# A change to a kernel

A Trainium2 kernel in raw Bass. Each change is traced through the code before it is run; then its result is given, and at the end why.

## The inputs

From the reference program:

~~~python
D_MODEL = 1024
BATCH = 1
SEQ = 2048
DEPTH = 1
CHUNK = 64
D_MIX = D_MODEL
HEAD_DIM = 64
NORM_EPS = 1e-6
RWKV_WIDTH = D_MIX // 2
RWKV_HEADS = RWKV_WIDTH // HEAD_DIM
DECAY_LORA = 32
ICLR_LORA = 32
GATE_LORA = 96
RWKV_COLS = 3 * RWKV_WIDTH + DECAY_LORA + ICLR_LORA + GATE_LORA
GN_EPS = 64e-5
ATT_WIDTH = D_MIX - RWKV_WIDTH
ATT_Q_HEADS = ATT_WIDTH // HEAD_DIM
ATT_KV_HEADS = 2
ATT_GROUP = ATT_Q_HEADS // ATT_KV_HEADS
WINDOW = 128
WINDOW_CHUNKS = WINDOW // CHUNK
KEY_BAND = WINDOW_CHUNKS * CHUNK
ATT_COLS = (ATT_Q_HEADS + 2 * ATT_KV_HEADS) * HEAD_DIM
IN_COLS = RWKV_COLS + ATT_COLS
REL_BUCKETS = 32
REL_MAX_DIST = 128
NEG_INF = -1e30
N_GROUPS = 4
EXPERTS_PER_GROUP = 8
N_EXPERTS = N_GROUPS * EXPERTS_PER_GROUP
TOP_K = 2
D_EXPERT = D_MODEL // 2
ROW_BLOCK = 128
kernel_name = "hybrid_rwkv7_swa_sink_hmoe_block"
~~~

The reference program's inputs, by name, type and shape:

~~~text
x: float32 [1, 2048, 1024]
c: float32 [1, 1024]
ada_w: float32 [1, 1024, 6144]
ada_b: float32 [1, 6144]
norm1_g: float32 [1, 1024]
w_in: float32 [1, 1024, 2464]
rwkv_shift_mix: float32 [1, 1696]
rwkv_w0: float32 [1, 512]
rwkv_w2: float32 [1, 32, 512]
rwkv_a0: float32 [1, 512]
rwkv_a2: float32 [1, 32, 512]
rwkv_g2: float32 [1, 96, 512]
rwkv_k_k: float32 [1, 512]
rwkv_k_a: float32 [1, 512]
rwkv_r_k: float32 [1, 8, 64]
rwkv_ln_w: float32 [1, 512]
rwkv_ln_b: float32 [1, 512]
q_norm_g: float32 [1, 64]
k_norm_g: float32 [1, 64]
attn_sinks: float32 [1, 8]
rel_bias: float32 [32, 8]
w_out: float32 [1, 1024, 1024]
norm2_g: float32 [1, 1024]
router_grp_w: float32 [1, 1024, 4]
router_grp_b: float32 [1, 4]
router_exp_w: float32 [1, 1024, 32]
router_exp_b: float32 [1, 32]
exp_w1: float32 [1, 32, 1024, 512]
exp_w3: float32 [1, 32, 1024, 512]
exp_w2: float32 [1, 32, 512, 1024]
~~~

## The kernel

This version passes the check below. Parts that the changes do not touch are left out, as marked.

~~~python
from contextlib import ExitStack
import numpy as np
import concourse.bass as bass
from concourse import mybir
F32 = mybir.dt.float32
I32 = mybir.dt.int32
U32 = mybir.dt.uint32
ALU = mybir.AluOpType
ACT = mybir.ActivationFunctionType
AX = mybir.AxisListType
D = 1024
T = 2048
P = 128
NT = T // P
KD = D // P
CHUNK = 64
HD = 64
C = 512
H = C // HD
# ... lines 20 to 34 left out
NG, EG, NE, FE = 4, 8, 32, 512
NR = NG + NE
LANES = 4
LR = P // LANES
# ... lines 39 to 44 left out
NLOAD = PIECES * (NE + LANES - 1)
PIECE_LOADS = (NLOAD - NLOAD // 2, NLOAD // 2)
LEVELS = (1, 2, 4, 8, 16, 32)
# ... lines 48 to 72 left out
PK = {}
# ... lines 74 to 129 left out
class Banks:
# ... lines 131 to 135 left out
        at = uses.index(use)
        if use in early:
# ... lines 138 to 141 left out
    def wait_free(self, pe, bank, use, t):
        self.sync.wait(pe, f"{self.prefix}{bank}_free", self._nth(bank, use, t))
    def full(self, ins, bank):
        ins.then_inc(self.sync[f"{self.prefix}{bank}_full"], 1)
    def wait_full(self, eng, bank, use, t):
        if isinstance(t, int) and t < 0:
            return
        self.sync.wait(eng, f"{self.prefix}{bank}_full", self._nth(bank, use, t) + 1)
    def free(self, ins, bank):
        ins.then_inc(self.sync[f"{self.prefix}{bank}_free"], 1)
    def wait_read(self, eng, bank, use, t):
        if isinstance(t, int) and t < 0:
            return
        self.sync.wait(eng, f"{self.prefix}{bank}_free", self._nth(bank, use, t) + 1)
class Arena:
    def __init__(self, tensor, at=0):
        self.tensor, self.at = tensor, at
# ... lines 159 to 162 left out
def split(ap, a):
    return ap.rearrange("p (a b) -> p a b", a=a)
# ... lines 165 to 167 left out
def setup(nc, S, ps, V, ins, dram):
# ... lines 169 to 173 left out
    own = CHUNK - 1
    with nc.Block() as block:
# ... lines 176 to 196 left out
        def _(act):
# ... lines 198 to 200 left out
            act.dma_start(V["rows"], ins["rows"].to_broadcast([P, NROWS])).then_inc(S["params"], 16)
# ... lines 202 to 207 left out
            act.activation(V["bias_sb"][0:QH, :], ps[0][0:QH, 0:RELS], ACT.Copy).then_inc(S["bias_copied"], 1)
# ... lines 209 to 215 left out
            for dst, lo, hi in ((V["bias_first"][0:64], 0, 64), (V["bias_v"][0:64, :, 64:128], 64, 128),
                                (V["bias_v"][64:128, :, 64:192], 0, 128)):
                act.dma_start(dst, by_query[:, :, own + lo:own + hi]).then_inc(S["bias_in"], 16)
# ... lines 219 to 278 left out
        mm = pe.matmul(out[:, 4 * i:4 * i + 4], rows[:, P * i:P * i + P], every32[:, 0:4], start=True, stop=True)
    return mm
def add_cols(dve, V, n, sums):
    name, at = MOD_COLS[n]
# ... lines 283 to 285 left out
def load_pack(eng, S, W, dram, n, b):
    eng.dma_start(W[f"pk{b}"], dram["mid"][bass.ds(n, 1)].rearrange("a p n -> (a p) n")).then_inc(S[f"pack{b}"], 16)
def pass1(nc, S, ps, V, W, ins, dram, nt):
    B = Banks(S, "a", USES1, nt, ahead=("xT", "r", "k", "v", "lora", "q", "kv"))
    bank = {b: ps[i] for b, i in BANK1.items()}
    k, col, row, pk = V["k"], V["col"], V["row"], V["pk"]
# ... lines 292 to 309 left out
    with nc.Block() as block:
        @block.sync
        def _(sp):
# ... lines 313 to 317 left out
            def store(t, b):
                S.wait(sp, "ya", t + 1)
                sp.sem_inc(S["sp_passed"], 1)
# ... lines 321 to 333 left out
        def _(pe):
# ... lines 335 to 356 left out
            def in_tok(g, name, w0, w, ks=range(KD)):
                def go(n, b):
# ... lines 359 to 363 left out
                    if ks[-1] == KD - 1:
                        B.full(mm, name)
                return go
            def turn_l(n, b):
# ... lines 368 to 370 left out
                B.full(pe.transpose(bank["C3"][0:LORA_G, P:2 * P], V["lt"][:, LORA_WA:], ident), "C3")
            def lora1(t, b):
# ... lines 373 to 380 left out
                B.full(zw, "C0")
                B.full(za, "C1")
# ... lines 383 to 385 left out
                B.full(mm, "C2")
            def nbc(t, b):
# ... lines 388 to 392 left out
                B.full(mm, "C0")
            def tok(uses):
                def go(t, b):
                    S.wait(pe, "ew3", t + 1)
                    src = {"tokA": lambda c: pk["AR_v"][:, c, 0, :], "tokB": lambda c: split(pk["BT"], 4)[:, c, :],
                           "tokK": lambda c: split(pk["KT"], 4)[:, c, :], "tokV": lambda c: V["f"][b][:, 2 * CC + c, :]}
                    for use, name in uses:
# ... lines 400 to 402 left out
                        B.full(mm, name)
# ... lines 404 to 410 left out
                    B.full(mm, "C3")
                return go
            def att2(t, b):
                S.wait(pe, "qn", t + 1)
                for name, use, n, base in (("T0", "qT", 4, 0), ("T1", "kT", 2, C)):
# ... lines 416 to 418 left out
                    B.full(mm, name)
            def att3(g):
                def go(t, b):
                    B.wait_read(pe, "T0", "qT", t)
                    B.wait_read(pe, "T1", "kT", t)
                    for i in range(4):
# ... lines 425 to 432 left out
                        if i >= 2:
                            B.full(mm, name)
                return go
            def att4(g):
                def go(t, b):
                    S.wait(pe, "probs", 2 * t + g + 1)
                    for half, name in enumerate(("T0", "T1")):
                        B.wait_free(pe, name, f"P{g}", t)
                        for i in range(2):
                            for part in range(2):
                                mm = pe.transpose(bank[name][:, 256 * i + P * part:256 * i + P * part + P],
                                                  V["Pm_v"][:, 2 * half + i, P * part:P * part + P], ident)
                        B.full(mm, name)
# ... lines 446 to 466 left out
        def _(act):
# ... lines 468 to 473 left out
            def xT(n, b):
                for half, name in enumerate(("T0", "T1")):
                    B.wait_full(act, name, "xT", n)
                    if half == 0:
                        B.wait_full(act, "A0", "q", n - 1)
                    for i in range(4):
                        c = 4 * half + i
                        a = act.activation(V["hT"][:, c, :], bank[name][:, P * i:P * i + P], ACT.Identity,
                                           scale=V["s1"][:, c:c + 1], bias=V["b1"][:, c:c + 1])
                        if i == 3:
                            B.free(a, name)
            def ev(g):
                name, index = IN_GROUPS[g]
                def go(n, b):
# ... lines 488 to 490 left out
                    if g == "lora":
                        act.activation(V["raw_v"][0:LORA_WA, 12, 1:P + 1], bank[name][0:LORA_WA, 0:P], ACT.Copy)
                        a = act.activation(V["raw_v"][0:LORA_G, 13, 1:P + 1], bank[name][0:LORA_G, P:2 * P], ACT.Copy)
                    else:
                        a = act.activation(V["raw_v"][:, 4 * index:4 * index + 4, 1:P + 1],
                                           split(bank[name][:, :], 4), ACT.Copy)
                    B.free(a, name)
                return go
            def ev_l(n, b):
                B.wait_full(act, "A1", "kv", n)
                B.wait_full(act, "C3", "lora", n - 1)
                act.activation(V["lt"], bank["A1"][:, 2 * P:KV_COLS], ACT.Copy).then_inc(S["lt"], 1)
            def ev_q(n, b):
                B.wait_full(act, "A0", "q", n)
                B.free(act.activation(V["qkv"][b][:, 0:C], bank["A0"][:, :], ACT.Copy), "A0")
            def ev_kv(n, b):
                B.wait_full(act, "A1", "kv", n)
                S.wait(act, "pv", 2 * n)
                B.free(act.activation(V["qkv"][b][:, C:768], bank["A1"][:, 0:2 * P], ACT.Copy), "A1")
# ... lines 510 to 518 left out
            def ew1(t, b):
                S.wait(act, "ew3", t)
                for name, use, out, bias in (("C0", "zw", "sw", "w0"), ("C1", "za", "sa", "a0")):
# ... lines 522 to 525 left out
                    B.free(a, name)
                S.wait(act, "stored", 16 * t)
                B.wait_full(act, "C2", "gate", t)
                B.free(act.activation(pk["gate"], bank["C2"][:, :], ACT.Copy), "C2")
# ... lines 530 to 533 left out
            def tok(use):
                def go(t, b):
                    B.wait_full(act, "T0", use, t)
                    B.free(act.activation(pk[use[3]], bank["T0"][:, :], ACT.Copy), "T0")
# ... lines 538 to 542 left out
            def att2(t, b):
                B.wait_full(act, "T0", "qT", t)
                B.free(act.activation(V["qT"], bank["T0"][:, :], ACT.Copy), "T0")
                B.wait_full(act, "T1", "kT", t)
                B.free(act.activation(V["kT_v"][:, :, 64:KEYS], split(bank["T1"][:, 0:256], 2), ACT.Copy), "T1")
            def att3(g):
                def go(t, b):
# ... lines 550 to 556 left out
                    if g == 1:
                        act.activation(V["kT_v"][:, :, 0:64], V["kT_v"][:, :, 128:192], ACT.Copy)
                        act.drain()
                return go
            def att4(g):
                def go(t, b):
                    B.wait_full(act, "T0", f"P{g}", t)
                    S.wait(act, "pv", 2 * t + g)
                    B.free(act.activation(V["PT"][:, 0:2, :], split(bank["T0"][:, :], 2), ACT.Copy), "T0")
# ... lines 566 to 601 left out
        def _(dve):
# ... lines 603 to 621 left out
            def att1(t, b):
                S.wait(dve, "sqk", t + 1)
                dve.tensor_reduce(V["ms10"], split(V["sqk"], 10), AX.X, ALU.add)
# ... lines 625 to 641 left out
            def ew2(t, b):
# ... lines 643 to 645 left out
                B.free(dve.tensor_scalar(V["sq"], bank["C0"][:, :], 1e-24, None, ALU.max), "C0")
                dve.drain()
                dve.reciprocal(V["sq"], V["sq"])
            def ew3(t, b):
# ... lines 650 to 660 left out
                Pb, AR = V["Pb_v"], pk["AR_v"]
                q4 = lambda ap: ap.rearrange("p c (q n) -> p c q n", q=2)
                dve.tensor_tensor(q4(AR[:, :, 0, :]), V["kk"].rearrange("p (c q n) -> p c q n", c=CC, q=2),
                                  Pb[:, :, 0:64].rearrange("p (c q) n -> p c q n", q=2), ALU.mult)
                dve.tensor_tensor(q4(AR[:, :, 1, :]), q4(f[:, 0:CC, :]),
                                  Pb[:, :, 1:65].rearrange("p (c q) n -> p c q n", q=2), ALU.mult)
                dve.drain()
                dve.tensor_tensor(pk["BT"], V["bb"], V["Pinv"], ALU.mult)
                dve.tensor_tensor(pk["KT"], V["kp"], V["Pinv"], ALU.mult)
                dve.tensor_copy(pk["PC"].unsqueeze(2), Pb[:, :, 64:65]).then_inc(S["ew3"], 1)
            def tok(use):
                def go(t, b):
                    B.wait_full(dve, "T1", use, t)
                    B.free(dve.tensor_copy(pk[use[3]], bank["T1"][:, :]), "T1")
# ... lines 675 to 677 left out
                    B.free(dve.tensor_copy(pk["bon"], bank["C3"][:, 0:8]), "C3")
                return go
            def att3(g):
                def go(t, b):
                    S.wait(dve, "probs", 2 * t + g)
                    for i in (0, 1):
                        name = f"C{i}"
                        B.wait_full(dve, name, f"L{g}", t)
                        B.free(dve.scalar_tensor_tensor(V["L"][:, i:4:2, :], split(bank[name][:, 0:2 * KEYS], 2),
                                                        HD ** -0.5, V["bias_v"][:, 4 * g + i:4 * g + 4:2, :],
                                                        ALU.mult, ALU.add), name)
                    g4 = slice(4 * g, 4 * g + 4)
                    dve.drain()
                    dve.tensor_reduce(V["negm"][:, g4], V["L"], AX.X, ALU.max)
# ... lines 692 to 700 left out
            def att4(g):
                def go(t, b):
                    B.wait_full(dve, "T1", f"P{g}", t)
                    S.wait(dve, "pv", 2 * t + g)
                    B.free(dve.tensor_copy(V["PT"][:, 2:4, :], split(bank["T1"][:, :], 2)), "T1")
                return go
            def att5(t, b):
# ... lines 708 to 713 left out
                dve.tensor_tensor(split(pk["ya"], QH), split(bank["C2"][:, :], QH), per_channel(V["den"], HD), ALU.mult).then_inc(S["ya"], 1)
# ... lines 715 to 717 left out
def views(nc, ctx):
    total = 53200
    arena = ctx.enter_context(nc.sbuf_tensor("arena", [P, total], F32))
    V = {}
    a = Arena(arena)
    for name, w in (("idx", 2 * NT), ("top_w", 2 * NT), ("s2", KD), ("b2", KD), ("consts", NCONST), ("cols", NCOLS),
                    ("rows", NROWS)):
        V[name] = a.take(w)
# ... lines 726 to 729 left out
    V["row"] = lambda n: V["rows"][:, ROWS[n][0]:ROWS[n][1]]
    for name in ("s1", "b1"):
        V[name] = a.take(KD)
# ... lines 733 to 746 left out
        V[name] = a.take(w)
# ... lines 748 to 751 left out
        V[name] = a.take(w)
# ... lines 753 to 757 left out
        V[name] = a.take(w)
# ... lines 759 to 762 left out
    V["pk"] = {n: V["pk_all"][:, lo:hi] for n, (lo, hi) in PK.items()}
    V["pk"]["AR_v"] = V["pk"]["AR"].rearrange("p (c e n) -> p c e n", c=CC, e=2)
    assert a.at <= total, a.at
    s = Arena(arena, tail)
    V["ada_slots"] = [split(s.take(KD * 512), KD) for _ in range(2)]
    for name, w in (("csig", KD), ("cs", KD), ("onehot", RELS), ("bias_sb", RELS),
                    ("rel_bias", QH), ("mod0", 512), ("mod1", 512)):
        V[name] = s.take(w)
    assert s.at <= total, s.at
    V["mod"] = [V["mod0"], V["mod1"]]
    return V, arena, total
_LV = range(1, len(LEVELS))
USES2 = {"Z0": ("M", *(f"z{l}" for l in _LV), "G", "U0", "U1"),
         "Z1": ("M", *(f"z{l}" for l in _LV), "I", "U0", "U1"),
         "X0": ("M", "t0", *(f"x{l}" for l in _LV), "WT"),
         "X1": ("M", "t0", *(f"x{l}" for l in _LV), "WT", "D0", "D1"),
         "YE": ("y",), "YO": ("y",),
         "O0": ("yT", "o", "hT", "rl"), "O1": ("yT", "o", "hT")}
BANK2 = {b: i for i, b in enumerate(("O0", "O1", "Z0", "Z1", "X0", "X1", "YE", "YO"))}
def views2(V, arena, total):
    a = Arena(arena, V["base_end"])
    for name, w in (("w_out", KD * D), ("w_router", KD * NR), ("gt1", D), ("pk0", NPK), ("pk1", NPK), ("MT", 4 * CHUNK * H),
                    ("XX", 2 * C), ("Z", C), *((f"ET{l}", C) for l in _LV), ("G", C), ("U0", C),
                    ("WT", C), ("U", C), ("Stmp", C // 2), ("mu", 8), ("var", 8), ("rsy", 8), ("yc", C), ("sqy", C),
                    ("vb", C), ("yT", D), ("tmp", D), ("x1", D), ("xn2", D), ("h2T", D), ("junk2", D), ("ss2", 1),
                    ("ms2", 1), ("rs2", 1), ("g8", 8), ("m8", 8), ("i8", 8), ("gid", 1), ("ngm", 1), ("ge", 4), ("gs", 1),
                    ("ex", NE), ("eq", NE), ("off", NE), ("e8", 8), ("ei8", 8), ("dd", 1), ("de", 1), ("w0_", 1),
                    ("pre", (NT + 1) * NE), ("ada0", KD * 512), ("ada1", KD * 512), ("mod0", 512), ("mod1", 512), ("gt2", D)):
        if name == "mod0":
# ... lines 792 to 797 left out
    W = {n[1:]: v for n, v in V.items() if n[0] == "2"}
    for n in ("w_out", "w_router", "yT", "h2T"):
        W[n] = split(W[n], KD)
    for n in ("MT", "Z", *(f"ET{l}" for l in _LV)):
        W[n] = split(W[n], H)
    W["XX"] = W["XX"].rearrange("p (g o n) -> p g o n", g=2, o=2)
    W["ET"] = {l: W[f"ET{l}"] for l in _LV}
    W["ada"] = [split(W[f"ada{i}"], KD) for i in range(2)]
    W["mod"] = [W["mod0"], W["mod1"]]
    W["pk"] = []
    for b in range(2):
        pk = {n: W[f"pk{b}"][:, lo:hi] for n, (lo, hi) in PK.items()}
        pk["AR"] = pk["AR"].rearrange("p (c e n) -> p c e n", c=CC, e=2)
        W["pk"].append(pk)
    for n in ("i8", "ei8"):
        W[n] = W[n].bitcast(U32)
    return W
def pass2(nc, S, ps, V, W, ins, dram, nt):
    B = Banks(S, "b", USES2, nt, ahead=sum((USES2[b] for b in ("Z0", "Z1", "X0", "X1", "YE")), ()))
    bank = {b: ps[i] for b, i in BANK2.items()}
# ... lines 818 to 825 stand in the diff
    by_head = lambda ap: ap.rearrange("p (c e n) -> p c e n", c=CC, e=2)
    M_BANKS = (("Z0", "Z1"), ("X0", "X1"))
    MODS = len(ADA_PIECES) - MOD1
    MODS_FIRST = 2
    def once(step, at):
        return lambda n, b: step() if n == at else None
    def mods(step):
        return {f"mod{i}": once(lambda i=i: step(i), 0 if i < MODS_FIRST else 1) for i in range(MODS + 1)}
    chunk = [slice(CHUNK * q, CHUNK * q + CHUNK) for q in range(2)]
    last = len(LEVELS) - 1
    ORDER = (("Z2", 1), ("ss2", -1), ("X2", 1), ("mod2", 1), ("Z3", 1), ("norm2", -1), ("X3", 1), ("mod0", 1), ("mod3", 1),
             ("h2T", -1), ("Z4", 1), ("h2", -1), ("X4", 1), ("mod4", 1), ("route", -1), ("Z5", 1), ("gn1", 0), ("X5", 1),
             ("mod1", 1), ("mod5", 1), ("gn2", 0), ("Wg", 1), ("mod6", 1), ("Yv", 1), ("Wt", 1), ("mod7", 1),
             ("Wi", 1), ("mod8", 1), ("yT", 0), ("load", 2), ("S0a", 1), ("o0", 0), ("o1", 0), ("S0b", 1), ("pick", -1), ("o2", 0),
             ("o3", 0), ("S1a", 1), ("o4", 0), ("o5", 0), ("S1b", 1), ("Ma", 2), ("Mb", 2), ("mean", 1), ("o6", 0),
             ("o7", 0), ("o8", 0), ("o9", 0), ("o10", 0), ("o11", 0), ("o12", 0), ("o13", 0), ("o14", 0), ("o15", 0),
             ("weigh", -1), ("res0", 0), ("x2", 2), ("nrm", 1), ("Z1", 2), ("var", 1), ("res1", 0), ("X1", 2), ("sq2", 0))
# ... lines 843 to 855 left out
    with nc.Block() as block:
# ... lines 857 to 890 left out
        def _(pe):
            def wait_pack(n, b):
                S.wait(pe, f"pack{b}", 16 * (n // 2) + 16 if isinstance(n, int) else 8 * (n - b) + 16)
            def M(g):
                def go(n, b):
                    wait_pack(n, b)
                    pk = W["pk"][b]
                    for name in M_BANKS[g]:
                        B.wait_free(pe, name, "M", n)
                    pe.sem_inc(S["pe_passed"], 1)
                    for i in range(2):
                        c = 2 * g + i
                        for f, key in enumerate(("BT", "KT")):
                            for q in range(2):
# ... lines 905 to 930 stand in the diff
                        S.wait(pe, "et", 4 * n + l - 1)
                    for g in range(2):
                        if l == 1:
# ... lines 934 to 940 stand in the diff
                    for g in range(2):
# ... lines 942 to 955 stand in the diff
                    B.wait_read(pe, f"X{g}", f"x{last}", n)
                for q in range(2):
                    B.wait_free(pe, f"X{q}", "WT", n)
                pe.sem_inc(S["pe_passed"], 1)
                for c in range(CC):
# ... lines 961 to 973 stand in the diff
                    B.wait_free(pe, name, "y", n)
                pe.sem_inc(S["pe_passed"], 1)
                for c in range(CC):
                    for e, name in enumerate(("YE", "YO")):
                        for q in range(2):
                            h = 2 * c + e
                            pe.matmul(bank[name][chunk[q], hs(c)], MT[chunk[q], h, 192:256], pk["V"][chunk[q], hs(h)],
                                      start=(c == 0), stop=False, skip_group_check=True)
            def scan(q, part):
                rows = chunk[q]
                def products(n, b):
                    pk = W["pk"][b]
                    if q == 0:
                        for g in range(2):
                            B.wait_read(pe, f"X{g}", "WT", n)
                    S.wait(pe, "state", 2 * n + q)
                    for name in ("Z0", "Z1"):
                        B.wait_free(pe, name, f"U{q}", n)
                    pe.sem_inc(S["pe_passed"], 1)
                    for c in range(CC):
                        for e, name in enumerate(("Z0", "Z1")):
                            hd = slice(64 * e, 64 * e + 64)
                            mm = pe.matmul(bank[name][rows, hs(c)], W["WT"][hd, 256 * q + 64 * c:256 * q + 64 * c + 64],
                                           St[hd, c, :], start=True, stop=True)
                            if c == CC - 1:
                                B.full(mm, name)
                    for c in range(CC):
                        for e, name in enumerate(("YE", "YO")):
                            hd = slice(64 * e, 64 * e + 64)
                            mm = pe.matmul(bank[name][rows, hs(c)], pk["AR"][hd, c, 1, rows],
                                           St[hd, c, :], start=False, stop=False, skip_group_check=True)
                    if q == 1:
                        mm.then_inc(S["y_state"], 1)
                def update(n, b):
                    pk = W["pk"][b]
                    B.wait_free(pe, "X1", f"D{q}", n)
                    for e in range(2):
                        B.wait_read(pe, f"Z{e}", f"U{q}", n)
                    pe.sem_inc(S["pe_passed"], 1)
                    for c in range(CC):
                        for i, (f, rhs) in enumerate((("B", W["U"]), ("K", pk["V"]))):
                            for e in range(2):
                                h = 2 * c + e
                                mm = pe.matmul(bank["X1"][64 * e:64 * e + 64, hs(c)], pk[f][rows, hs(h)], rhs[rows, hs(h)],
                                               start=(i == 0), stop=(i == 1))
                    B.full(mm, "X1")
                    if q == 1:
                        S.wait(pe, "y_state", n + 1)
                        pe.sem_inc(S["pe_passed"], 1)
                        for c in range(CC):
                            for e, name in enumerate(("YE", "YO")):
                                for r in range(2):
                                    h = 2 * c + e
                                    mm = pe.matmul(bank[name][chunk[r], hs(c)], MT[chunk[r], h, 64:128],
                                                   W["U"][chunk[r], hs(h)],
                                                   start=False, stop=(c == CC - 1), skip_group_check=True)
                                if c == CC - 1:
                                    B.full(mm, name)
                return (products, update)[part]
            def yT(t, b):
                pk = W["pk"][b]
# ... lines 1035 to 1037 left out
                for e, (name, src) in enumerate((("O1", pk["ya"]), ("O0", W["yc"]))):
                    B.wait_free(pe, name, "yT", t)
                    if ends:
                        B.wait_read(pe, f"Z{e}", "U1", t)
                    if name == "O0":
                        S.wait(pe, "yr", t + 1)
                    for c in range(CC):
                        mm = pe.transpose(bank[f"Z{e}" if ends else name][:, P * c:P * c + P], src[:, P * c:P * c + P], ident)
                    B.full(mm, name)
# ... lines 1047 to 1053 left out
            def o(n0, kk):
                def go(t, b):
# ... lines 1056 to 1067 left out
                    if stop:
                        B.full(mm, name)
                return go
            def h2T(t, b):
                S.wait(pe, "xn2", t + 1)
                for g in range(2):
# ... lines 1074 to 1077 left out
                    B.full(mm, f"O{g}")
            def route(t, b):
# ... lines 1080 to 1084 left out
                B.full(mm, "O0")
            def mod(i):
# ... lines 1087 to 1091 left out
                if i >= 1:
                    rows = W["mod"][(n - 1) % 2]
                    pe.wait_ge(S["mod_read"], n)
                    pe.wait_ge(S["mod_added"], n - 1)
                    if n - 1 in MOD_COLS:
                        mm = mod_cols(pe, bank["O1"], rows, k("every32"))
                    else:
                        mm = pe.matmul(bank["O1"][:, :], k("every32"), rows, start=True, stop=True)
                    mm.then_inc(S["mod_T"], 1)
            run(pe, {**mods(mod), "Ma": M(0), "Mb": M(1), "x2": x2, **{f"Z{l}": Zl(l) for l in _LV}, **{f"X{l}": Xl(l) for l in _LV},
                     "Wg": Wg, "Wt": Wt, "Wi": Wi, "Yv": Yv,
                     **{f"S{q}{'ab'[part]}": scan(q, part) for q in range(2) for part in range(2)}, "yT": yT,
                     **{f"o{8 * n0 + kk}": o(n0, kk) for n0 in range(2) for kk in range(KD)}, "h2T": h2T,
                     "route": route})
        @block.scalar
        def _(act):
# ... lines 1108 to 1120 stand in the diff
                B.free(act.activation(W["G"], bank["Z0"][:, :], ACT.Copy), "Z0")
            def Wt(n, b):
                for q in range(2):
                    B.wait_full(act, f"X{q}", "WT", n)
                    B.free(act.activation(W["WT"][:, 256 * q:256 * q + 256], bank[f"X{q}"][:, 0:256], ACT.Copy), f"X{q}")
            def nrm(t, b):
                S.wait(act, "yc", t + 1)
                act.activation(W["sqy"], W["yc"], ACT.Square).then_inc(S["sqy"], 1)
            def yT(t, b):
                for i, name in ((1, "O1"), (0, "O0")):
                    B.wait_full(act, name, "yT", t)
                    src = bank[f"Z{1 - i}" if t == nt - 1 else name]
                    B.free(act.activation(W["yT"][:, 4 * i:4 * i + 4, :], split(src[:, :], 4), ACT.Copy), name)
# ... lines 1134 to 1136 left out
            def h2T(t, b):
# ... lines 1138 to 1143 left out
                B.free(a, "O0")
# ... lines 1145 to 1150 left out
            run(act, {"x2": x2, **{f"X{l}": Xl(l) for l in _LV}, "Wg": Wg, "Wt": Wt, "nrm": nrm, "yT": yT, "sq2": norm2, "h2": h2T, "pick": pick, "weigh": weigh})
        @block.gpsimd
        def _(pool):
            def et(l):
                def go(n, b):
                    pool.tensor_tensor(ET[l], MT[:, :, 0:CHUNK], level[:, l:l + 1, :].to_broadcast([P, H, CHUNK]),
                                       ALU.mult).then_inc(S["et"], 1)
                return go
            def M(g):
                def go(n, b):
                    S.wait(pool, "xt2", 2 * n + g + 1)
                    hd = slice(4 * g, 4 * g + 4)
                    pool.tensor_tensor(ET[1][:, hd, :], MT[:, hd, 0:CHUNK], level[:, 1:2, :].to_broadcast([P, 4, CHUNK]),
# ... lines 1164 to 1168 left out
            def gn1(t, b):
                B.wait_full(pool, "O1", "yT", t - 1)
                pool.tensor_tensor(split(W["vb"], H), split(W["pk"][b]["V"], H), per_channel(W["pk"][b]["bon"], HD),
# ... lines 1172 to 1176 left out
            run(pool, {"Ma": M(0), "Mb": M(1), **{f"Z{l - 2}": et(l) for l in _LV if l > 2}, "var": var, "gn1": gn1,
                       "ss2": norm2, "x2": et(2)})
        @block.vector
        def _(dve):
            def M(g):
                def go(n, b):
                    for e, name in enumerate(M_BANKS[g]):
                        B.wait_full(dve, name, "M", n)
                        B.free(dve.tensor_tensor(MT.rearrange("p (c e) n -> p c e n", e=2)[:, 2 * g:2 * g + 2, e, :],
                                                 split(bank[name][:, :], 2),
# ... lines 1187 to 1193 stand in the diff
                                      ALU.add).then_inc(S["xt2"], 1)
                return go
            def Zl(l):
                def go(n, b):
                    for g in range(2):
                        B.wait_full(dve, f"Z{g}", f"z{l}", n)
                        B.free(dve.tensor_tensor(Z[:, 4 * g:4 * g + 4, :], split(bank[f"Z{g}"][:, 0:256], 4),
                                                 k("ident64").unsqueeze(1).to_broadcast([P, 4, CHUNK]), ALU.add), f"Z{g}")
                return go
            def Wstep(n, b):
                B.wait_full(dve, "Z1", "I", n)
                B.free(dve.tensor_copy(W["U0"], bank["Z1"][:, :]), "Z1")
            def scan(q):
                rows = slice(64 * q, 64 * q + 64)
                def go(n, b):
                    if q == 0:
                        dve.drain()
                    for e in range(2):
                        B.wait_full(dve, f"Z{e}", f"U{q}", n)
                        B.free(dve.tensor_tensor(by_head(W["U"])[rows, :, e, :], split(bank[f"Z{e}"][rows, 0:256], CC),
                                                 by_head(W["U0"])[rows, :, e, :], ALU.add), f"Z{e}")
                    B.wait_full(dve, "X1", f"D{q}", n)
                    B.free(dve.tensor_tensor(W["Stmp"], V["S"], bank["X1"][:, 0:256], ALU.add), "X1")
                    dve.drain()
                    pc = W["pk"][b]["PC"].rearrange("p (c q) -> p c q", q=2)[:, :, q:q + 1].to_broadcast([P, CC, HD])
                    dve.tensor_tensor(St, split(W["Stmp"], CC), pc, ALU.mult).then_inc(S["state"], 1)
                return go
            def mean(t, b):
                mu = W["mu"].rearrange("p (c e) -> p c e", e=2)
                yc = by_head(W["yc"])
                for e, name in enumerate(("YE", "YO")):
                    B.wait_full(dve, name, "y", t)
                    dve.tensor_reduce(mu[:, :, e:e + 1], split(bank[name][:, 0:256], CC), AX.X, ALU.add)
# ... lines 1227 to 1230 left out
                for e, name in enumerate(("YE", "YO")):
                    B.free(dve.tensor_tensor(yc[:, :, e, :], split(bank[name][:, 0:256], CC),
                                             mu[:, :, e:e + 1].to_broadcast([P, CC, HD]), ALU.subtract), name)
                dve.engine_nop().then_inc(S["yc"], 1)
            def var(t, b):
                S.wait(dve, "sqy", t + 1)
                dve.tensor_reduce(W["var"], split(W["sqy"], H), AX.X, ALU.add)
                dve.drain()
                dve.tensor_scalar(W["var"], W["var"], 1.0 / HD, 64e-5, ALU.mult, ALU.add).then_inc(S["vary"], 1)
            def gn1(t, b):
                S.wait(dve, "rsy", t + 1)
                dve.tensor_tensor(split(W["yc"], H), split(W["yc"], H), per_channel(W["rsy"], HD), ALU.mult)
# ... lines 1243 to 1246 left out
            def gn2(t, b):
# ... lines 1248 to 1251 left out
                dve.tensor_tensor(W["yc"], W["yc"], W["pk"][b]["gate"], ALU.mult).then_inc(S["yr"], 1)
            def res(n0):
                def go(t, b):
                    S.wait(dve, "xres", 16 * t + 16)
                    cols = slice(512 * n0, 512 * n0 + 512)
                    B.wait_full(dve, f"O{n0}", "o", t)
                    B.free(dve.tensor_tensor(W["tmp"][:, cols], bank[f"O{n0}"][:, :], W["gt1"][:, cols], ALU.mult), f"O{n0}")
# ... lines 1259 to 1263 left out
            def h2T(t, b):
# ... lines 1265 to 1268 left out
                B.free(i, "O1")
# ... lines 1270 to 1277 left out
            def route(t, b):
# ... lines 1279 to 1282 left out
                B.free(dve.tensor_tensor(W["ex"], bank["O0"][:, NG:NR], rb[:, NG:NR], ALU.add), "O0")
# ... lines 1284 to 1343 left out
            run(dve, {**mods(mod), "Ma": M(0), "Mb": M(1), **{f"Z{l}": Zl(l) for l in _LV}, "Wi": Wstep, "S0a": scan(0),
# ... lines 1345 to 1349 left out
def views3(V, arena, total):
    W = {}
# ... lines 1352 to 1355 left out
        W[name] = a.take(w)
# ... lines 1357 to 1367 left out
        W[name] = W[name].bitcast(U32)
    for name in ("row_tok", "row_y", "need", "load", "nblk"):
        W[name] = W[name].bitcast(I32)
    a = Arena(arena, V["base_end"])
    for name in ("oh0", "oh1", "ohs", "pre"):
        W[name] = V["2" + name]
# ... lines 1374 to 1376 left out
        W[name] = a.take(w)
    for name in ("cnt", "nbi", "eb"):
        W[name] = a.take(NE)
    W["first_n"] = a.take(2 * NE)
    assert D + FE >= 3 * NT * NE and FE >= 10 * NT + 4 + NE
    for i, name in enumerate(("destf", "desti", "lo", "hi", "lane")):
        W[name] = W["hT"][:, 2 * NT * i:2 * NT * i + 2 * NT]
    for i, name in enumerate(("qf", "q2", "q3", "nq")):
        W[name] = W["hT"][:, 10 * NT + i:10 * NT + i + 1]
    W["pstart"] = W["hT"][:, 10 * NT + 4:10 * NT + 4 + NE]
    for name in ("qi", "qend", "jq", "seg_at", "seg_end", "live", "start", "key", "apart", "at0",
                 "wait0"):
        W[name] = a.take(1)
    W["an"], W["less"] = a.take(2), a.take(3)
    for name in ("nbi", "desti", "lo", "hi", "qi", "needi"):
        W[name] = W[name].bitcast(I32)
# ... lines 1393 to 1401 left out
def experts(nc, S, ps, V, W, ins, dram):
# ... lines 1403 to 1407 left out
    bank = dict(zip(("HA", "HB", "HT", "X0", "X1", "Y0", "Y1"), ps))
    xT, hT, h = split(W["xT"], KD), split(W["hT"], FE // P), W["h"]
    rows = [slice(LR * j, LR * j + LR) for j in range(LANES)]
    slot = [W["slots"][:, SLOT * j:SLOT * j + SLOT] for j in range(LANES)]
    FH = FE // 2
    with nc.Block() as block:
        @block.sync
        def _(sp):
            for r in range(2):
                sp.sem_inc(S[f"piece{r}"], 16)
            sp.wait_ge(S["tables"], 1)
            nblk = sp.value_load(W["nblk"][0:1, 0:1], min_val=1, max_val=NB)
            def load(u, r):
                src = sp.value_load(W["load"][0:1, bass.ds(2 * u + r, 1)], min_val=0, max_val=NE * PIECES - 1)
                dst = sp.value_load(W["load"][0:1, bass.ds(2 * u + (NLOAD + r), 1)], min_val=0, max_val=DUMP + PIECE)
                free = sp.value_load(W["load"][0:1, bass.ds(2 * u + (2 * NLOAD + r), 1)], min_val=1,
                                     max_val=PIECES * NB + 1)
                sp.wait_ge(S[f"piece{r}"], 16 * u + 16)
                sp.wait_ge(S["phases"], free)
                sp.sem_inc(S["sp_passed"], 1)
                sp.dma_start(W["slots"][:, bass.ds(dst, PIECE)],
                             ins["wex"][bass.ds(src, 1)].rearrange("a p n -> (a p) n"),
                             cond=free < nblk * PIECES + 1).then_inc(S[f"piece{r}"], 16)
# ... lines 1431 to 1457 left out
        def _(pe):
# ... lines 1459 to 1471 left out
            pe.sem_inc(S["phases"], 1)
# ... lines 1473 to 1479 left out
            def turn_x(b):
                pe.wait_ge(S["xg"], 16 * b + 16)
                for g in range(2):
                    for i in range(4):
                        c = 4 * g + i
                        mm = pe.transpose(bank[f"X{g}"][:, P * i:P * i + P], W["xg"][:, P * c:P * c + P], ident)
# ... lines 1486 to 1488 left out
            with pe.Fori(0, NB) as b:
                with pe.If(b < nblk):
# ... lines 1491 to 1495 left out
                    def up(p, g, ks):
                        for kk in ks:
                            at = PIECE * p + D * (kk % (KD // 2)) + 2 * FH * g
                            for j in range(LANES):
                                mm = pe.matmul(bank[("HA", "HB")[g]][rows[j], :], xT[:, kk, rows[j]],
# ... lines 1501 to 1507 left out
                    def down(g, n0):
                        for c in (2 * g, 2 * g + 1):
                            for j in range(LANES):
                                at = 2 * PIECE + D * c + 512 * n0
                                mm = pe.matmul(bank[f"Y{n0}"][rows[j], :], hT[:, c, rows[j]], slot[j][:, at:at + 512],
# ... lines 1513 to 1533 left out
        def _(act):
            def turned_x(b):
                act.wait_ge(S["x_turned"], b + 1)
                for c in range(KD):
                    a = act.activation(xT[:, c, :], bank[f"X{c // 4}"][:, P * (c % 4):P * (c % 4) + P], ACT.Identity,
# ... lines 1539 to 1543 left out
            with act.Fori(0, NB) as b:
                with act.If(b < nblk):
                    for g, name in enumerate(("HA", "HB")):
# ... lines 1547 to 1556 left out
            act.sem_inc(S["act_passed"], 1)
        @block.vector
        def _(dve):
# ... lines 1560 to 1567 left out
            first, nb = W["first_n"][:, 0:NE], W["first_n"][:, NE:]
# ... lines 1569 to 1573 left out
            dve.tensor_reduce(W["eb"][:, 0:1].unsqueeze(2), nb.unsqueeze(1), AX.X, ALU.add)
# ... lines 1575 to 1578 left out
            do(dve.tensor_reduce(first.unsqueeze(2), ee(W["larger"]), AX.X, ALU.add))
            do(dve.tensor_scalar(W["qf"], W["eb"][:, 0:1], float(LANES - 1), None, ALU.add))
            dve.tensor_scalar(W["pstart"], first, float(LR), None, ALU.mult)
# ... lines 1582 to 1593 left out
            do(dve.tensor_reduce(W["an"].unsqueeze(2), pick, AX.X, ALU.add))
# ... lines 1595 to 1602 left out
            do(dve.scalar_tensor_tensor(W["key"], W["start"], float(P), k("cand")[:, 2:3], ALU.mult, ALU.add))
# ... lines 1604 to 1622 left out
            do(dve.tensor_copy(W["at"][0:1, 1:], ps[3][0:1, 0:NB]))
# ... lines 1624 to 1648 left out
            to, after = ps[4][0:1, NLOAD:2 * NLOAD], ps[4][0:1, 2 * NLOAD:3 * NLOAD]
# ... lines 1650 to 1654 left out
            dve.tensor_tensor(W["load"][0:1, NLOAD:2 * NLOAD], to, W["spare"][0:1, :], ALU.add).then_inc(S["tables"], 1)
# ... lines 1656 to 1693 left out
            dve.sem_inc(S["y_read"], 1)
# ... lines 1695 to 1756 left out
def program(nc, ins, out, nt=NT, stages=9):
    with ExitStack() as ctx:
        S = Sync(nc, ctx)
        ps = [ctx.enter_context(nc.psum_tensor(f"ps{i}", [P, 512], F32)) for i in range(8)]
        V, arena, total = views(nc, ctx)
# ... lines 1762 to 1766 left out
        W = views2(V, arena, total)
# ... lines 1768 to 1772 left out
        W = views3(V, arena, total)
# ... lines 1774 to 1782 left out
def host_arrays(inputs):
# ... lines 1784 to 1795 left out
    rows = np.concatenate([a[n].reshape(-1) for n in ("rwkv_ln_w", "rwkv_ln_b", "q_norm_g", "k_norm_g", "attn_sinks",
# ... lines 1797 to 1805 left out
def kernel(**inputs):
# ... lines 1807 to 1810 left out
    ins = {n: nc.dram_tensor(n, v.shape, mybir.dt.from_np(v.dtype), kind="ExternalInput").ap() for n, v in arrays.items()}
# ... lines 1812 to 1815 left out
~~~

## The check

Each version is built for the chip and then run in the instruction-level simulator with its race detector on. The run must end, and the outputs must be finite and agree with the reference within bounds. A version can fail by a data race, a semaphore race, a deadlock, NaN or inf, wrong values, a read of memory that it has not written, or a refusal by the build. The simulator fills memory that was never written with NaN and refuses most reads of bytes that still belong to an earlier tile. The race detector takes semaphore waits and drains, with what follows from them, as order. Queue order serves between TensorE's matmuls and transposes, except in the row-tile case below; on another engine it does not order a compute instruction's write after an earlier compute instruction's read, whatever the distance. It also counts as data races, when nothing orders them, two engines on one PSUM bank and 32-partition quadrant, reads included; two matmuls from different row tiles of one tiling mode into one bank and quadrant; and two Pool instructions in which different Q7 cores both read or both write the same 16 partitions, the cores being counted from each operand's start partition. A wait on an engine's compute instruction covers its earlier compute instructions. Most reads of SBUF or PSUM bytes last written under another tensor's name are refused, padding included.

## Change 1, to the kernel above

~~~diff
--- before.py
+++ after.py
@@ -818,8 +818,8 @@
     k, row = V["k"], V["row"]
     ident, level = k("ident"), split(k("level"), len(LEVELS))
     MT, XX, Z, ET = W["MT"], W["XX"], W["Z"], W["ET"]
-    X, XT = (lambda rows, h: XX[rows, h // 4, 0, CHUNK * (h % 4):CHUNK * (h % 4) + CHUNK],
-             lambda rows, h: XX[rows, h // 4, 1, CHUNK * (h % 4):CHUNK * (h % 4) + CHUNK])
+    XT, X = (lambda q, h: XX[chunk[q], h // 4, q, CHUNK * (h % 4):CHUNK * (h % 4) + CHUNK],
+             lambda q, h: XX[chunk[1 - q], h // 4, q, CHUNK * (h % 4):CHUNK * (h % 4) + CHUNK])
     St = split(V["S"], CC)
     half = lambda h: (64 * (h % 2), h // 2)
     hs = lambda h: slice(HD * h, HD * h + HD)
@@ -905,26 +905,41 @@
                                 for e, name in enumerate(M_BANKS[g]):
                                     hd = slice(64 * e, 64 * e + 64)
                                     at = P * c + CHUNK * q
-                                    mm = pe.matmul(split(bank[name][chunk[q], 256 * i + 128 * f:256 * i + 128 * f + 128], 2),
+                                    to = 256 * i + 128 * f
+                                    if f == 0:
+                                        pe.matmul(bank[name][chunk[1 - q], to:to + CHUNK], pk[key][hd, at:at + CHUNK],
+                                                  pk["AR"][hd, c, 0, chunk[q]], start=True, stop=True)
+                                        pe.matmul(bank[name][chunk[q], to + CHUNK:to + 2 * CHUNK], pk[key][hd, at:at + CHUNK],
+                                                  pk["AR"][hd, c, 1, chunk[q]], start=True, stop=True)
+                                        continue
+                                    mm = pe.matmul(split(bank[name][chunk[q], to:to + 2 * CHUNK], 2),
                                                    pk[key][hd, at:at + CHUNK], pk["AR"][hd, c, :, chunk[q]],
                                                    start=True, stop=True)
                                     if i == f == q == 1:
                                         B.full(mm, name)
                 return go
-            def blocks(name, lhs, rhs, heads, at=0, first=True, last=True):
-                if first:
-                    pe.sem_inc(S["pe_passed"], 1)
+            def blocks(name, lhs, rhs, heads):
+                pe.sem_inc(S["pe_passed"], 1)
                 for i, h in enumerate(heads):
-                    for rows in chunk:
-                        mm = pe.matmul(bank[name][rows, at + CHUNK * i:at + CHUNK * i + CHUNK], lhs(rows, h), rhs(rows, h),
+                    for q in range(2):
+                        mm = pe.matmul(bank[name][chunk[q], CHUNK * i:CHUNK * i + CHUNK], lhs(q, h), rhs(q, h),
                                        start=True, stop=True)
-                if last:
-                    B.full(mm, name)
+                B.full(mm, name)
+            def level_out(g, r, half, h):
+                at = 256 * g + CHUNK * (h % 4)
+                return bank[f"X{r}"][chunk[half], at:at + CHUNK]
             def x2(n, b):
+                for r in range(2):
+                    B.wait_free(pe, f"X{r}", "t0", n)
                 for g in range(2):
                     S.wait(pe, "xt2", 2 * n + g + 1)
-                    B.wait_free(pe, f"X{g}", "t0", n)
-                    blocks(f"X{g}", XT, lambda rows, h: k("ident64")[rows, :], range(4 * g, 4 * g + 4))
+                    pe.sem_inc(S["pe_passed"], 1)
+                    for h in range(4 * g, 4 * g + 4):
+                        for r in range(2):
+                            pe.matmul(level_out(g, r, r, h), Z[chunk[r], h, :], k("ident64")[chunk[r], :], start=True, stop=True)
+                        for r in range(2):
+                            mm = pe.matmul(level_out(g, r, 1 - r, h), k("ident64")[chunk[r], :], Z[chunk[r], h, :], start=True, stop=True)
+                    B.full(mm, f"X{g}")
             def Zl(l):
                 def go(n, b):
                     if l > 1:
@@ -934,7 +949,7 @@
                             S.wait(pe, "et1", 2 * n + g + 1)
                         B.wait_read(pe, f"X{g}", f"x{l - 1}" if l > 1 else "t0", n)
                         B.wait_free(pe, f"Z{g}", f"z{l}", n)
-                        blocks(f"Z{g}", lambda rows, h: ET[l][rows, h, :], X, range(4 * g, 4 * g + 4))
+                        blocks(f"Z{g}", lambda q, h: ET[l][chunk[1 - q], h, :], X, range(4 * g, 4 * g + 4))
                 return go
             def Xl(l):
                 def go(n, b):
@@ -942,14 +957,19 @@
                         heads = range(4 * g, 4 * g + 4)
                         B.wait_read(pe, f"Z{g}", f"z{l}", n)
                         B.wait_free(pe, f"X{g}", f"x{l}", n)
-                        if l < last:
-                            blocks(f"X{g}", XT, lambda rows, h: Z[rows, h, :], heads, last=False)
-                        blocks(f"X{g}", lambda rows, h: Z[rows, h, :], XT, heads, at=256, first=(l == last))
+                        pe.sem_inc(S["pe_passed"], 1)
+                        for h in heads:
+                            if l < last:
+                                for q in range(2):
+                                    pe.matmul(level_out(g, q, 1 - q, h), XT(q, h), Z[chunk[q], h, :], start=True, stop=True)
+                            for q in range(2):
+                                mm = pe.matmul(level_out(g, q, q, h), Z[chunk[q], h, :], XT(q, h), start=True, stop=True)
+                        B.full(mm, f"X{g}")
                 return go
             def Wg(n, b):
                 pk = W["pk"][b]
                 B.wait_free(pe, "Z0", "G", n)
-                blocks("Z0", lambda rows, h: MT[rows, h, 128:192], lambda rows, h: pk["V"][rows, hs(h)], range(H))
+                blocks("Z0", lambda q, h: MT[chunk[q], h, 128:192], lambda q, h: pk["V"][chunk[q], hs(h)], range(H))
             def Wt(n, b):
                 pk = W["pk"][b]
                 for g in range(2):
@@ -961,13 +981,13 @@
                     for e in range(2):
                         for q in range(2):
                             mm = pe.matmul(bank[f"X{q}"][64 * e:64 * e + 64, hs(c)], pk["A"][chunk[q], hs(2 * c + e)],
-                                           XT(chunk[q], 2 * c + e), start=True, stop=True)
+                                           XT(q, 2 * c + e), start=True, stop=True)
                             if e == 1 and c == CC - 1:
                                 B.full(mm, f"X{q}")
             def Wi(n, b):
                 B.wait_read(pe, "Z0", "G", n)
                 B.wait_free(pe, "Z1", "I", n)
-                blocks("Z1", XT, lambda rows, h: W["G"][rows, hs(h)], range(H))
+                blocks("Z1", XT, lambda q, h: W["G"][chunk[q], hs(h)], range(H))
             def Yv(n, b):
                 pk = W["pk"][b]
                 for name in ("YE", "YO"):
@@ -1108,13 +1128,17 @@
             def x2(n, b):
                 for g in range(2):
                     B.wait_full(act, f"X{g}", "t0", n)
-                    B.free(act.activation(XX[:, g, 0, :], bank[f"X{g}"][:, 0:256], ACT.Copy), f"X{g}")
+                    for r in range(2):
+                        a = act.activation(XX[:, g, 1 - r, :], bank[f"X{r}"][:, 256 * g:256 * g + 256], ACT.Copy)
+                    B.free(a, f"X{g}")
             def Xl(l):
-                o = 1 if l == last else 0
                 def go(n, b):
                     for g in range(2):
                         B.wait_full(act, f"X{g}", f"x{l}", n)
-                        B.free(act.activation(XX[:, g, o:, :], split(bank[f"X{g}"][:, 256 * o:], 2 - o), ACT.Copy), f"X{g}")
+                        for q in range(2):
+                            to = chunk[q] if l == last else slice(0, P)
+                            a = act.activation(XX[to, g, q, :], bank[f"X{q}"][to, 256 * g:256 * g + 256], ACT.Copy)
+                        B.free(a, f"X{g}")
                 return go
             def Wg(n, b):
                 B.wait_full(act, "Z0", "G", n)
@@ -1187,7 +1211,7 @@
                                                  k("mmask").unsqueeze(1).to_broadcast([P, 2, 4 * CHUNK]), ALU.mult), name)
                     dve.drain()
                     hd = slice(4 * g, 4 * g + 4)
-                    xt = split(XX[:, g, 1, :], 4)
+                    xt = Z[:, hd, :]
                     dve.tensor_tensor(xt, MT[:, hd, 0:CHUNK], level[:, 0:1, :].to_broadcast([P, 4, CHUNK]), ALU.mult)
                     dve.drain()
                     dve.tensor_tensor(xt, xt, k("ident64").unsqueeze(1).to_broadcast([P, 4, CHUNK]),
~~~

### Trace

**Step 1. The hunks in order.**
- Accessors: `XT(q, h)` becomes `XX[chunk[q], h // 4, q, ...]`, and `X(q, h)` becomes `XX[chunk[1 - q], h // 4, q, ...]`.
- `M` on PE: for `f == 0` one matmul becomes two. The 64 columns at `to` go to `chunk[1 - q]`, the next 64 to `chunk[q]`. Banks Z0, Z1, X0, X1.
- `blocks`: loses `at`, `first`, `last`; passes `q` to its lambdas.
- New `level_out(g, r, half, h)`: bank `X{r}`, partitions `chunk[half]`, columns from `256 * g`.
- PE `x2`: waits for both X banks first, reads `Z` rather than `XT`, writes through `level_out`.
- `Zl`: operands at `chunk[1 - q]`, output at `chunk[q]` of `Z{g}`.
- `Xl`: outputs through `level_out`.
- `Wg`, `Wt`, `Wi`: new index form.
- ACT `x2` and `Xl`: each `g` reads columns `256 * g` of both X0 and X1, then frees `X{g}`.
- DVE `M`: `xt` is `Z[:, hd, :]`.

**Step 2. `M`: are the split matmuls legal, and which row tile writes where?** Operands are `pk[key][hd, ...]` and `pk["AR"][hd, c, 0, chunk[q]]`, both on partitions `64 * e` onward, so the row tile is e. The bank is `M_BANKS[g][e]`. Row tile 0 writes only Z0 or X0, and row tile 1 only Z1 or X1. For q=0, i=0, f=0: columns 0:64 on partitions 64:128, columns 64:128 on partitions 0:64. For q=1 the halves swap, so all 128 partitions of those columns are written. `B.full` still sits on the f=1 matmul at i=f=q=1, the last one issued for its bank. Outputs are fp32, within one bank. This closes on `name` being indexed by e.

**Step 3. DVE `M` writing `Z`: can it overwrite a `Z` still being read?** `ORDER` has `("X5", 1)` before `("Ma", 2)`. DVE first does `B.wait_full(dve, name, "M", n)`, which waits on PE matmuls issued after X5, and a wait on an engine's compute instruction covers its earlier compute instructions. Later, DVE `Zl(1)` writes `Z` after `B.wait_full(dve, f"Z{g}", f"z{l}", n)`, which follows PE's `x2` reads. The initial `Z` bytes come from the two DVE operations, and `S["xt2"]` signals them. No conflict here.

**Step 4. Do values keep their places?** `MT[:, hd, 0:CHUNK]` now holds sub-chunk q on `chunk[1 - q]`, and so does `Z` in `M`. PE `x2` with r=0 puts the transpose of `Z[chunk[0]]` into X0 half 0 and a plain copy into X0 half 1. ACT writes X0 into `XX[:, g, 1, :]`. Then `XT(1, h)`, on chunk[1] slot 1, is `Z[chunk[0]]`, which is sub-chunk 1's block, and `X(1, h)`, on chunk[0] slot 1, is its transpose. `Zl` multiplies `ET[l][chunk[1 - q]]` with `X(q, h)`, both on the same partitions, and puts the product on `chunk[q]`. `Xl` puts `XT(q).T @ Z` on half 1-q of bank `X{q}` and `Z.T @ XT(q)` on half q; ACT copies bank q to slot q, which matches the accessors. The algebra holds, as far as the printed masks show; the contents of `mmask` and `level` are left out.

**Step 5. Two row tiles in one X bank and quadrant?** In `x2`, `Z[chunk[r], h, :]` and `k("ident64")[chunk[r], :]` start at `64 * r`, and the bank is `X{r}`. In `Xl`, the operands are on `chunk[q]` and the bank is `X{q}`. So X0 takes only row tile 0 and X1 only row tile 1. In `Zl`, row tile 1-q writes only `chunk[q]` of its bank, so the quadrants are disjoint. The TensorE hazard is avoided.

**Step 6. Are the two engines kept apart on X0 and X1?** Before the change, group g lived entirely in bank `X{g}`: PE wrote g=1 into X1 while ACT drained g=0 from X0. Now each group spans both banks. PE `x2`, chunk n:
- waits for both X0 and X1 to be free for `"t0"`;
- g=0: waits `xt2 >= 2n + 1`, writes columns 0:256 of X0 and X1, both halves; `B.full(mm, "X0")`;
- g=1: waits `xt2 >= 2n + 2`, then writes columns 256:512 of X0 and X1, both halves.

ACT `x2`, g=0: `B.wait_full(act, "X0", "t0", n)`, then `act.activation(XX[:, g, 1 - r, :], bank[f"X{r}"][:, 256 * g:256 * g + 256], ACT.Copy)` for r=0 and r=1. That reads all 128 partitions of X0 and X1 while PE may be issuing its g=1 matmuls into the same banks and quadrants.

The question is what orders those. The only wait before PE's g=1 writes is on `xt2`, which DVE increments in `M(1)`. For n=0 that is `xt2 >= 2`, and DVE reaches it without any dependence on ACT's `x2`. The `B.wait_free` calls come before g=0, so they cannot name ACT's g=0 read, which itself depends on g=0 being full. `pe.sem_inc(S["pe_passed"], 1)` waits for nothing. ACT's g=0 read is likewise not ordered after the g=1 matmuls, because it waits only for X0 full. Disjoint columns do not help: the Trainium skill's PSUM page says that two engines colliding on one bank and 32-partition quadrant raise an error even at disjoint columns, and the check counts this as a data race.

**Step 7. Does `Xl` repeat it?** For l=1, g=0: PE waits `z1` read from Z0 and X0 free, writes columns 0:256 of both X banks, and signals X0 full. For g=1 it waits `B.wait_read(pe, "Z1", "z1", n)` and `B.wait_free(pe, "X1", "x1", n)`. The latter refers to X1's preceding use, `t0`, freed already. It does not cover ACT's `x1` g=0 read, whose free is on X0. PE then writes X0 and X1 beside that ACT read. At l=3 the same lines apply. At l=5, ACT reads only `chunk[q]` of bank `X{q}`, but PE's g=1 writes are `level_out(1, q, q, h)`, the same halves. The pair recurs at every level.

Could PE's g=0 writes to X1 precede ACT's previous g=1 read? `Zl(l)` does `B.wait_read` for both X0 and X1 of the preceding use, so that direction is ordered.

**Step 8. Remaining places.** `Wg`, `Wt` and `Wi` keep operands on equal partitions: `XT(q, 2 * c + e)` with `pk["A"][chunk[q], ...]`, and `XT(q, h)` with `W["G"][chunk[q], ...]`. In `Wt`, the bank is `X{q}` and the row tile is q. At the last level ACT writes `XX[chunk[q], g, q, :]`, which is exactly what `XT` reads. Full and free counts per use remain one per bank, since each `g` still signals `X{g}` once each way, so no deadlock arises from counting. No new allocation is made.

**Step 9. Weighing.** Layout, operand partitions, row tiles and counts hold. What does not hold is the handover of the X banks: per-group full and free signals remain, though each group now occupies both banks. PE's g=1 matmuls in `x2` are unordered against ACT's g=0 copies of X0 and X1, already at the first chunk, and again in each `Xl`. No wait found in the printed lines closes it, so a PSUM bank conflict reported as a data race is the forecast first failure.

Verdict before the run: it fails with a data race (chance of passing: 4 in 100).

### Result

The version failed with a data race.

~~~text
PsumBankConflict: PSUM bank conflict (core 0): PE WRITE(ps4) and the earlier Activation READ(ps4) both use PSUM bank 4, partitions 0-31, and nothing orders them: the earlier instruction is Activation instruction #798 and engine PE is only synchronized with Activation instructions through #797.
Prior Instruction I-18110 : ACT Activation wait:S[s_bX0_full]>=2 out=[dt.float32@arena_set+26109:[[53200, 128], [1, 256]]] in=[dt.float32@ps4_set:[[512, 128], [1, 256]], 0, 1, 0] func=ActivationFunctionType.Copy 
Current Instruction I-8260 :  PE Matmult out=[dt.float32@ps4_set+256:[[512, 64], [1, 64]]] in=[dt.float32@arena_set+1360:[[53200, 64], [1, 64]], dt.float32@arena_set+27133:[[53200, 64], [1, 64]]] start_tensor_calc=True stop_tensor_calc=True tile_size=(64, 64) tile_position=(0, 0) 
~~~

## Trying a fix

Step 6 found this fault. ACT #798, waiting `s_bX0_full>=2`, is the g=0, r=0 copy out of `ps4`, bank X0; the PE write at `ps4_set+256` is group 1's first matmul. Step 7's `Xl` has the same slip, so both ACT functions need X1's full signal before copying.

~~~diff
--- before.py
+++ after.py
@@ -1129,4 +1129,5 @@
                 for g in range(2):
                     B.wait_full(act, f"X{g}", "t0", n)
+                for g in range(2):
                     for r in range(2):
                         a = act.activation(XX[:, g, 1 - r, :], bank[f"X{r}"][:, 256 * g:256 * g + 256], ACT.Copy)
@@ -1136,4 +1137,5 @@
                     for g in range(2):
                         B.wait_full(act, f"X{g}", f"x{l}", n)
+                    for g in range(2):
                         for q in range(2):
                             to = chunk[q] if l == last else slice(0, P)
~~~

ACT now reads either X bank only after both groups' matmuls. PE's next writes there follow `Zl` or `Wt`, which wait for both reads. PE's group 1 waits on DVE and on earlier frees, not on ACT's group 0 copy, so no cycle appears. Semaphore counts and space stay the same. The left-out masks could still hide wrong values in the swapped halves, but the index algebra agrees, so a pass is likely. Chance of passing: 85 in 100.

The patched version passed the check.

The patch adds no wait: it moves ACT's wait for X1's full signal ahead of the group 0 copies. The run confirms that this order cures the conflict and that the swapped halves give values within bounds; the patched version was not run on a chip. It gives up the overlap of ACT's group 0 copies with PE's group 1 matmuls. "both ACT functions need X1's full signal" is too strong: holding PE's group 1 until ACT's group 0 free would also order the pair. The `Xl` hunk was not tested alone.

## Why change 1 failed

The rule goes by bank and 32-partition quadrant, in the check and on the Trainium skill's PSUM page. Before the change, group g of `x2` and `Xl` used only `X{g}`, so PE's group 1 wrote a different bank from the one that ACT drained for group 0.

A run on a chip could go wrong: the page has TensorE writes against ScalarE reads in one bank and quadrant raising `PSUM_COLLISION`, with colliding reads mostly returning wrong data. Whether these two overlap in time on a chip is not run.

The trace in hindsight. Step 6 decided it and names the reported pair.

Step 5's "X0 takes only row tile 0 and X1 only row tile 1" holds for `x2` and `Xl`, not for every use of the banks. The scan's `update` with q=0 reads `pk[f][rows, ...]` on partitions 0:64, so row tile 0 writes X1, after `B.wait_free(pe, "X1", "D0", n)`. The finding is untouched.

Step 7's recurrence in `Xl` follows from the same missing order; the failing run stopped earlier, so it was not seen. The patched version orders those copies too, and relies on the direction that step 7 found ordered through `Zl`. Step 4 leaned on the unprinted `mmask` and `level`; the patched version's pass bears its algebra out within the check's bounds.

To carry over. When a change spreads each group over banks that used to belong to one group, check that any two accesses by different engines to one PSUM bank and 32-partition quadrant, reads included, are ordered one way or the other, even where the columns differ.
